# A change to a kernel

A Trainium2 kernel in Tile. Each change is traced through the code before it is run; then its result is given, and at the end why.

## The inputs

From the reference program:

~~~python
D_MODEL = 1024
BATCH = 1
SEQ = 512
DEPTH = 1
ATT_GROUPS = ((128, 1), (512, 4), (2048, 16))
ATT_HEADS_PER_GROUP = 4
ATT_HEADS = ATT_HEADS_PER_GROUP * len(ATT_GROUPS)
ATT_HEAD_DIM = 128
ATT_BLOCK = 128
ATT_W = ATT_HEADS * ATT_HEAD_DIM
ATT_OUT_W = ATT_HEADS_PER_GROUP * ATT_HEAD_DIM
RET_HEADS = 4
RET_QK_DIM = D_MODEL // RET_HEADS
RET_V_DIM = 2 * D_MODEL // RET_HEADS
RET_QK_W = RET_HEADS * RET_QK_DIM
RET_V_W = RET_HEADS * RET_V_DIM
RET_CHUNK = 128
D_FF = 4 * D_MODEL
IN_SPLITS = (ATT_W, ATT_W, ATT_W, RET_QK_W, RET_QK_W, RET_V_W, RET_V_W, D_MODEL, D_MODEL)
IN_W = sum(IN_SPLITS)
EPS = 1e-6
DEPTH_2 = 2
N_A_LAYERS = DEPTH_2 // 2
N_B_LAYERS = DEPTH_2 - N_A_LAYERS
EXPAND = 2
CONV_D = EXPAND * D_MODEL
CONV_WIDTH = 3
N_HEADS = 16
HEAD_DIM = D_MODEL // N_HEADS
N_KV_GROUPS = 4
HEADS_PER_GROUP = N_HEADS // N_KV_GROUPS
ATTN_D = N_HEADS * HEAD_DIM
KV_D = N_KV_GROUPS * HEAD_DIM
N_BRANCH = 3
N_KV_STREAMS = 6
ROT_DIM = HEAD_DIM // 4
N_LOCAL = 2
def setup_inputs(seed=0):
    out = dict(first_inputs(seed))
    for name, value in second_inputs(seed + 1).items():
        if name != "x":
            out[name + "_2"] = value
    return out
def setup_inputs(seed=0):
    import zlib
    import numpy as np
    out = dict(_drawn_inputs(seed))
    spreads = {}
    factors = {'norm1_g': 2.975,
     'q_norm_g': 8.0,
     'k_norm_g': 8.0,
     'ret_gn_g': 7.076,
     'ret_gn_b': 7.146,
     'norm2_g': 2.84,
     'a_norm_2': 21.392,
     'kv_norm_2': 64.0,
     'cmp_pos_k_2': 64.0,
     'cmp_w1_k_2': 27.696,
     'cmp_w2_k_2': 28.568,
     'cmp_pos_v_2': 124.109,
     'b_norm_2': 64.0,
     'final_norm_2': 162.093,
     'w_kv_2': 3.305,
     'cmp_w1_v_2': 8.0,
     'cmp_w2_v_2': 6.757,
     'b_w_in_2': 3.22,
     'b_w_out_2': 3.173}
    for name, (base, spread) in spreads.items():
        noise = np.random.default_rng([zlib.crc32(name.encode()), seed]).standard_normal(out[name].shape)
        drawn = base * np.exp(spread * noise) if base else spread * noise
        out[name] = jnp.asarray(drawn.astype(out[name].dtype))
    for name, factor in factors.items():
        out[name] = (out[name] * factor).astype(out[name].dtype)
    return out
~~~

## The kernel

This version passes the check below. Parts that the changes do not touch are left out, as marked.

~~~python
import math
from collections import deque
from contextlib import ExitStack
import numpy as np
import concourse.bass as bass
import concourse.tile as tile
from concourse import mybir
from concourse._compat import with_exitstack
from concourse.masks import make_identity
F32 = mybir.dt.float32
F32R = mybir.dt.float32r
BF16 = mybir.dt.bfloat16
I32 = mybir.dt.int32
AF = mybir.ActivationFunctionType
ALU = mybir.AluOpType
AX = mybir.AxisListType
PSUM = bass.MemoryType.PSUM
DRAM = bass.MemoryType.DRAM
S = 512
D = 1024
NEG = -1e30
EPS = 1e-6
RS = -1.0 / 8192
RATE = (3.2, 1.7, 1.7, 2.0)
import os
VEC = {}
# ... lines 27 to 31 left out
NVEC = sum(v[1] for v in VEC.values())
class Weights:
    def __init__(self, nc, pool, ahead=1, ahead_dma=2):
        self.nc, self.pool = nc, pool
        self.plan, self.raws, self.ready = [], deque(), deque()
        self.n_dma = self.n_split = self.n_out = 0
        self.ahead, self.ahead_dma = ahead, ahead_dma
        self.todo, self.lazy, self.sub = deque(), False, nc.vector
    def raws_in(self, pool, bufs):
        while self.raws:
            self._split()
        self.raw_pool, self.raw_bufs = pool, bufs
    def _dma(self):
# ... lines 45 to 49 left out
        for j in range(0, nk, kt):
            raw = self.raw_pool.tile([128, 1024], F32, tag="raw", name="raw", bufs=self.raw_bufs)
# ... lines 52 to 61 left out
    def _split(self):
# ... lines 63 to 66 left out
        for j, raw in parts:
            wh, wl = (
                self.pool.tile([128, 1024], F32R, tag=t, name=t, bufs=4)[:, :kt * n].rearrange("p (k c) -> p k c", k=kt)
                for t in ("wh", "wl"))
            def part(k, j=j, raw=raw, wh=wh, wl=wl):
                if gain is None:
                    nc.scalar.activation(wh[:, k], raw[:, k], AF.Copy)
                    self.sub.tensor_sub(wl[:, k], raw[:, k], wh[:, k].bitcast(F32))
                else:
                    gk = gain[:, j + k:j + k + 1]
                    nc.scalar.activation(wh[:, k], raw[:, k], AF.Copy, scale=gk)
                    nc.vector.scalar_tensor_tensor(
                        wl[:, k], raw[:, k], gk, wh[:, k].bitcast(F32), op0=ALU.mult, op1=ALU.subtract)
# ... lines 80 to 88 left out
    def step(self, n=1):
        for _ in range(n):
            if self.todo:
                self.todo.popleft()()
    def get(self):
        self.n_out += 1
        self.step(len(self.todo))
        while self.n_dma < min(self.n_out + self.ahead_dma, len(self.plan)):
            self._dma()
        while self.n_split < min(self.n_out + self.ahead, len(self.plan)):
            self._split()
        return self.ready.popleft()
@with_exitstack
def block_kernel(ctx, tc, I, out):
    nc = tc.nc
    V, A, G, PE = nc.vector, nc.scalar, nc.gpsimd, nc.tensor
    P = 128
    cp = ctx.enter_context(tc.tile_pool(name="cp", bufs=1))
    wp = ctx.enter_context(tc.tile_pool(name="wp", bufs=4))
    st = ctx.enter_context(tc.tile_pool(name="st", bufs=4))
    dr = ctx.enter_context(tc.tile_pool(name="dr", bufs=1, space=DRAM))
    psg = ctx.enter_context(tc.tile_pool(name="psg", bufs=4, space=PSUM))
    psa = ctx.enter_context(tc.tile_pool(name="psa", bufs=1, space=PSUM))
    xin = I["x"][0].rearrange("(t p) d -> p t d", p=P)
    vec = cp.tile([P, NVEC], F32, name="vec")
    A.dma_start(out=vec, in_=I["vecs"])
    ident = cp.tile([P, P], F32, name="ident")
    make_identity(nc, ident)
    def vcol(name, a=None, b=None):
        o, n = VEC[name]
        return vec[:, o + (a or 0):o + (n if b is None else b)]
    ws = Weights(nc, wp)
    bg = deque()
    def tick(n=1):
        for _ in range(n):
            while bg:
                try:
                    next(bg[0])
                    break
                except StopIteration:
                    bg.popleft()
    def finish(gen):
        while gen in bg:
            tick()
    def rsqrt(dst, src, n, by=V):
        a = st.tile([P, 24], F32, tag="rs_a", name="rs_a")[:, :n]
# ... lines 135 to 149 left out
    def split_T(dst_h, dst_l, t, src, gain=None):
        for b in range(2):
            ps = psa.tile([P, 4, P], F32, tag="tr", name="tr", bufs=2)
# ... lines 153 to 159 left out
            else:
                y = rp.tile([P, 4, P], F32, tag="gx", name="gx", bufs=2)
# ... lines 162 to 165 left out
    def norm(src, xs, scale=None, by=V):
        v = st.tile([P, 1], F32, tag="msq", name="msq")
        A.activation(xs, src, AF.Square, scale=1.0 if scale is None else scale, accum_out=v)
        V.tensor_scalar(v, v, 1.0 / D, EPS, op0=ALU.mult, op1=ALU.add)
        r = st.tile([P, 1], F32, tag="rstd", name="rstd")
        rsqrt(r, v, 1, by)
        if scale is not None:
            by.tensor_tensor(r, r, scale, op=ALU.mult)
        V.tensor_scalar(xs, src, r, RS, op0=ALU.mult, op1=ALU.mult)
    late = []
    def arrive(t, xs, gain=None):
        x = cur["x"]
        if t < 2:
            late.append(lambda: split_T(*x, t, xs, gain))
        else:
            split_T(*x, t, xs, gain)
    def mm3(ps, lh, ll, rh, rl, start, stop, check=True):
        PE.matmul(ps, lh, rh, start=start, stop=False, skip_group_check=not check)
        PE.matmul(ps, lh, rl, start=False, stop=False, skip_group_check=not check)
        PE.matmul(ps, ll, rh, start=False, stop=stop, skip_group_check=not check)
    def gemm7(op, evac):
        banks = {}
        for name, o, at_ in (("p1", "a11", "g0"), ("p7", "s3", "g1"), ("p4", "a22", "g1"), ("p5", "s1", "os"),
# ... lines 189 to 191 left out
            if new:
                banks[at_] = [psa.tile([P, 512], F32, tag=at_[i], name="g") if at_ == "os" else
                              psg.tile([P, 512], F32, tag="g", name="g") for i in range(2)]
# ... lines 195 to 201 left out
    def st_unit(w, k0, c0, sums):
        d = {f"w{a + 1}{b + 1}": (w, k0 + 512 * a, 4, [(c0 + 512 * b, 512)], None) for a in range(2) for b in range(2)}
        d.update({n: (sums[n], 0, 4, [(0, 512)], None) for n in sums})
        return [d[n] for n in ("w11", "t3", "t4", "t1", "t2", "w21", "w22")]
    def st_sums(w, k0, c0):
        q = {(a, b): w[k0 + 512 * a:k0 + 512 * a + 512, c0 + 512 * b:c0 + 512 * b + 512]
             for a in range(2) for b in range(2)}
        t = {n: dr.tile([512, 512], F32, name=f"{n}_{len(st_names)}") for n in ("t1", "t2", "t3", "t4")}
        st_names.append(0)
        def put(n, src):
            return lambda: G.dma_start(out=t[n], in_=src)
        def add(n, src):
            return lambda: G.dma_start(out=t[n], in_=src, accum_op=ALU.add)
        return t, [put("t1", q[0, 0]), put("t3", q[0, 1]), add("t1", q[0, 1]), add("t3", q[1, 1]),
                   put("t2", t["t1"]), add("t2", q[1, 1]), put("t4", t["t2"]), add("t4", q[1, 0])]
    def operands(make, hold, first, h, r0, r1, scratch):
        def put(name, src):
            if h == 0:
                hold[name] = [make(name, x) for x in "hl"]
            hi, lo = (x[:, 2 * h:2 * h + 2] for x in hold[name])
            A.activation(hi, src, AF.Copy)
            V.tensor_sub(lo, src, hi.bitcast(F32))
# ... lines 224 to 239 left out
        put("s4", s2)
    def acc7(u, first, last, done, before=False):
        res = cur["res"]
        lo, hi = slice(0, 512), slice(512, 1024)
        def add(dst, ps, op=ALU.add):
            V.tensor_tensor(dst, dst, ps, op=op)
        def add_u(i, u):
            add(res[:, 2 + i, hi], u, ALU.subtract)
            add(res[:, 2 + i, lo], u)
            add(res[:, i, hi], u, ALU.subtract)
# ... lines 250 to 273 left out
    def gemm(xs_mode, xk, nu, evac, pace=1, halves=None):
        banks = [psg.tile([P, 512], F32, tag="g", name="g") for _ in range(4)]
# ... lines 276 to 298 left out
    def job(units, fn):
        ws.plan.extend(units)
        jobs.append(fn)
    def U(w, k0, nk, cols, gain=None, per=4):
        return [(w, k0 + 128 * u, min(per, nk), cols, None if gain is None else vcol(gain, u, u + min(per, nk)))
                for u in range(0, nk, per)]
    xp = ctx.enter_context(tc.tile_pool(name="xp", bufs=1))
    def new_x():
        return (xp.tile([P, 8, S], F32R, tag="xh", name="xh"), xp.tile([P, 8, S], F32R, tag="xl", name="xl"))
    cur = {}
    def xk(k):
        return cur["x"][0][:, k], cur["x"][1][:, k]
    fa, fr = ExitStack(), ExitStack()
    rp = fr.enter_context(tc.tile_pool(name="rp", bufs=1))
    ws.raws_in(rp, 4)
    pa = fa.enter_context(tc.tile_pool(name="pa", bufs=1))
    def page(tag, bufs, dt=F32, shape=(P, 4, S)):
        return pa.tile(list(shape), dt, tag=tag, name=tag, bufs=bufs)
    w_in = I["w_in"][0]
    gq = cp.tile([P, 12], F32, name="gq")
    rg2 = cp.tile([P, 32], F32, name="rg2")
# ... lines 320 to 334 left out
    vdram = {g: dr.tile([S, 512], F32, name=f"vdram{g}") for g in (1, 2)}
    sdram = dr.tile([S, 16], F32, name="sdram")
    wdram = dr.tile([S, 8], F32, name="wdram")
    st12 = cp.tile([P, 4, 16], F32, name="st12")
    st0 = cp.tile([P, 4, 8], F32, name="st0")
    w12 = cp.tile([P, 4, 8], F32, name="w12")
    w0 = cp.tile([P, 4, 4], F32, name="w0")
    def qk_block(g, which, col):
        def run():
            raw = page("rk", 2)
            ssq = st.tile([P, 16], F32, tag="ssq", name="ssq")
            at[which, g] = (raw, ssq)
            def evac(t, ps):
                A.activation(raw[:, t], ps, AF.Copy)
                sq = pa.tile([P, 4, P], F32, tag="s2", name="sq", bufs=8)
                A.activation(sq, ps.rearrange("p (h d) -> p h d", h=4), AF.Square)
                V.tensor_reduce(ssq[:, 4 * t:4 * t + 4], sq, axis=AX.X, op=ALU.add)
            gemm(True, xk, 2, evac, 2)
        job(U(w_in, 0, 8, [(col + g * 512, 512)]), run)
    def v_block(g):
        def run():
# ... lines 356 to 358 left out
            def evac(t, ps):
                if g == 0:
                    A.activation(vp_[:, t], ps, AF.Copy)
                else:
                    tmp = pa.tile([P, 512], F32, tag="s2", name="vtmp", bufs=8)
                    A.activation(tmp, ps, AF.Copy)
                    G.dma_start(out=vd[t * P:(t + 1) * P, :], in_=tmp)
# ... lines 366 to 370 left out
    def s2(shape, name, dt=F32):
        return pa.tile(shape, dt, tag="s2", name=name, bufs=8)
    def attn(g):
        tab = pa.tile([P, 4, 256], F32, tag="tab", name="tab", bufs=1)
        n = 256 if g == 0 else 128
        nc.sync.dma_start(out=tab[:, :, :n], in_=I[f"c_alibi{g}"])
        T = {}
        for which in "kq":
            raw, ssq = at.pop((which, g))
            r = st.tile([P, 16], F32, tag="rk16", name="rk16")
# ... lines 381 to 387 left out
            for h in range(4):
                ps = psa.tile([P, 4, P], F32, tag="tr", name="tr", bufs=2)
# ... lines 390 to 404 left out
        for r in range(4):
# ... lines 406 to 414 left out
            for h0 in range(0, 4, hp):
                ps = psa.tile([P, hp, nk * P], F32, tag="s", name="s")
# ... lines 417 to 427 left out
            po = psa.tile([P, 512], F32, tag="o", name="o")
            for kb in range(nk):
                ps = psa.tile([P, 4, P], F32, tag="tr", name="tr", bufs=2)
# ... lines 431 to 441 left out
    def merge():
        sn = cp.tile([P, 4, 16], F32, name="sn")
        G.dma_start(out=sn, in_=sdram.rearrange("(t p) s -> p t s", p=P))
        wn = cp.tile([P, 4, 8], F32, name="wn")
        e = cp.tile([P, 3, 4, 4], F32, name="e3")
        f = cp.tile([P, 4, 4, 4], F32, name="f3")
# ... lines 448 to 470 left out
        for i in range(4):
            a = o0[:, i].rearrange("p (h d) -> p h d", h=4)
            V.tensor_tensor(a, a, w0[:, i, :, None].to_broadcast([P, 4, P]), op=ALU.mult)
            ps = psa.tile([P, 4, P], F32, tag="tr", name="tr", bufs=2)
# ... lines 475 to 478 left out
        for r in range(4):
# ... lines 480 to 486 left out
            ps = psa.tile([P, 4, P], F32, tag="tr", name="tr", bufs=2)
# ... lines 488 to 500 left out
    def merge_start():
        at["gen"] = merge()
        bg.append(at["gen"])
    job([], merge_start)
    ya = {}
    def gate_a(cb):
        def run():
            y = page("y", 2)
            ya[cb] = y
            gemm(False, xk, 2, lambda i, ps: A.activation(y[:, i], ps, AF.Tanh, scale=0.5), 2)
        job(U(w_in, 0, 8, [(10752 + cb * 512, 512)]), run)
    def proj_a(cb):
        def run():
            finish(at["gen"])
            oah, oal = at["oa"]
            y = ya[cb]
            gemm(False, lambda k: (oah[:, k], oal[:, k]), 1,
                 lambda i, ps: V.scalar_tensor_tensor(y[:, i], y[:, i], 1.0, ps, op0=ALU.add, op1=ALU.mult))
        job(U(I["w_proj_a"][0], 0, 4, [(cb * 512, 512)]), run)
# ... lines 520 to 526 left out
    def sum_some(n, after):
        if sum_steps:
            tiny = rp.tile([P, 64], F32, tag="tiny", name="tiny", bufs=1)
            guard = G.tensor_copy(tiny[:, 0:1], after[:, 0:1])
            with tc.issue_after(guard.ins):
                for _ in range(min(n, len(sum_steps))):
                    sum_steps.popleft()()
    bacc = rp.tile([P, 8, S], F32, tag="res", name="bacc")
    rt = {}
    def split2(hi, lo, ps):
        A.activation(hi, ps, AF.Copy)
        V.tensor_sub(lo, ps, hi.bitcast(F32))
    def ret_qk(h):
        def run():
            hi, lo = page("rk", 2, F32R), page("rk", 2, F32R)
            rt["qk", h] = (hi, lo)
            gemm(False, xk, 2, lambda i, ps: split2(hi[:, i], lo[:, i], ps))
            sum_some(4, hi[:, 0].bitcast(F32))
        job(U(w_in, 0, 8, [(4608 + h * 256, 256), (5632 + h * 256, 256)]), run)
    def ret_v(h):
        def run():
            hi, lo = page("tk", 2, F32R), page("tk", 2, F32R)
            rt["v", h] = (hi, lo)
            gemm(True, xk, 2, lambda i, ps: split2(hi[:, i], lo[:, i], ps))
            sum_some(4, hi[:, 0].bitcast(F32))
            rt["gen", h] = ret(h)
            bg.append(rt["gen", h])
        job(U(w_in, 0, 8, [(6656 + h * 512, 512)]), run)
    def ret(h):
        qh, ql = rt.pop(("qk", h))
        vh, vl = rt.pop(("v", h))
        dec = pa.tile([P, 4, 256], F32, tag="tab", name="dec", bufs=1).rearrange("p a b -> p (a b)")[:, :512]
# ... lines 559 to 561 left out
        for i in range(4):
            n = S - i * P
            ps = psa.tile([P, 512], F32, tag="s", name="s")[:, :n]
# ... lines 565 to 579 left out
        for t in range(4):
            ps = psa.tile([P, 512], F32, tag="os"[t % 2], name="o")
# ... lines 582 to 584 left out
            bs = st.tile([P, 6], F32, tag="bs", name="bs")
            mv = st.tile([P, 2], F32, tag="mv", name="mv")
            V.bn_stats(bs, ps)
            V.bn_aggr(mv, bs)
            rs = st.tile([P, 1], F32, tag="rs", name="rs")
# ... lines 590 to 603 left out
        for f in range(4):
            ps = psa.tile([P, 4, P], F32, tag="tr", name="tr", bufs=2)
# ... lines 606 to 615 left out
    def ret_g(h):
        def run():
            sg = page("o", 3)
            def evac(i, ps):
                A.activation(sg[:, i], ps, AF.Tanh, scale=0.5)
                V.scalar_tensor_tensor(sg[:, i], sg[:, i], 1.0, ps, op0=ALU.add, op1=ALU.mult)
            gemm(False, xk, 2, evac)
            rt["sg", h] = sg
            sum_some(4, sg[:, 0])
        job(U(w_in, 0, 8, [(8704 + h * 512, 512)]), run)
    def proj_b(h):
        def run(cb):
            finish(rt["gen", h])
            oh, ol = rt["o", h]
            def evac(i, ps):
                dst = bacc[:, 4 * cb + i]
                if h == 0:
                    A.activation(dst, ps, AF.Copy)
                else:
                    V.tensor_tensor(dst, ps, dst, op=ALU.add)
                if h == 3 and cb == 0:
                    blend(0, i, rt["th"][:, i])
            gemm(False, lambda k: (oh[:, k], ol[:, k]), 1, evac)
            rt["pb"] = 2 * h + cb
        for cb in range(2):
            job(U(I["w_proj_b"][0], h * 512, 4, [(cb * 512, 512)]), lambda cb=cb: run(cb))
    for cb in range(2):
        gate_a(cb)
# ... lines 644 to 653 left out
    def gate_b(cb):
        def run():
            if cb == 0:
                th = rt["th"] = page("rk", 2)
                gemm(False, xk, 2, lambda i, ps: A.activation(th[:, i], ps, AF.Tanh, scale=0.5))
                return
            def evac(i, ps):
                t = s2([P, 512], "tb")
                A.activation(t, ps, AF.Tanh, scale=0.5)
                blend(1, i, t)
            gemm(False, xk, 2, evac)
        job(U(w_in, 0, 8, [(11776 + cb * 512, 512)]), run)
    def blend(cb, i, t):
        if i == 0:
            ya["hl", cb] = [page(*(("tk", 2), ("o", 3))[cb], F32R) for _ in range(2)]
        hi, lo = ya["hl", cb]
        V.scalar_tensor_tensor(t, t, 1.0, bacc[:, 4 * cb + i], op0=ALU.add, op1=ALU.mult)
        V.tensor_tensor(t, t, ya[cb][:, i], op=ALU.add)
        A.activation(hi[:, i], t, AF.Copy)
        V.tensor_sub(lo[:, i], t, hi[:, i].bitcast(F32))
# ... lines 674 to 676 left out
    def w_out(cb):
        def run():
            if cb == 0:
                cur["res"] = rp.tile([P, 4, D], F32, tag="res", name="res")
                for t in range(4):
                    nc.scalar.dma_start(out=cur["res"][:, t], in_=xin[:, t])
            def evac(t, ps):
                dst = cur["res"][:, t, cb * 512:(cb + 1) * 512]
                V.scalar_tensor_tensor(dst, ps, 0.5, dst, op0=ALU.mult, op1=ALU.add)
                if cb == 1:
                    if t == 0:
                        cur["x"] = new_x()
                    split_T(*cur["x"], t, cur["res"][:, t], "norm2")
            def yk(k):
                hi, lo = ya["hl", k // 4]
                return hi[:, k % 4], lo[:, k % 4]
            gemm(True, yk, 2, evac)
        job(U(I["w_out"][0], 0, 8, [(cb * 512, 512)]), run)
    for cb in range(2):
# ... lines 696 to 698 left out
    def ffn_start():
        fa.close()
        ff["p"] = fb.enter_context(tc.tile_pool(name="pb", bufs=1))
        ff["u"] = fft("u", (P, 2, 512), "u", 1)
        r2 = ff["r2"] = st.tile([P, 4], F32, tag="r2", name="r2")
        for t in range(4):
            v = st.tile([P, 1], F32, tag="msq", name="msq")
            A.activation(fft("xs", (P, D), "r1", 2), cur["res"][:, t], AF.Square, accum_out=v)
            V.tensor_scalar(v, v, 1.0 / D, EPS, op0=ALU.mult, op1=ALU.add)
            V.reciprocal(r2[:, t:t + 1], v)
            V.tensor_scalar(cur["res"][:, t], cur["res"][:, t], v, None, op0=ALU.mult)
    def fft(name, shape, tag, bufs, dt=F32):
        return ff["p"].tile(list(shape), dt, tag=tag, name=name, bufs=bufs)
    job([], ffn_start)
    def operand_tile(pool, bufs):
        return lambda name, x: pool.tile([P, 4, 256], F32R, tag=name + x, name=name,
                                         bufs=bufs if name in ("a11", "s3") else 1)
    def scratch_tile(pool):
        return lambda: pool.tile([P, 2, 256], F32, tag="sT", name="sT", bufs=3)
    def up(b):
        def run():
# ... lines 720 to 722 left out
            def evac(i, ps):
                if b % 2 and i % 2 == 0:
                    ff["r1"] = fft("r1", (P, 2, S), "r1", 2)
                r = ff["r1"][:, i % 2] if b % 2 else ff["r0"][:, i]
                A.activation(r, ps, AF.Relu)
                A.activation(r, r, AF.Square)
                if i % 2:
                    operands(operand_tile(ff["p"], 2), ff[b // 2], b % 2 == 0, i // 2, ff["r0"][:, i - 1:i + 1],
                             ff.get("r1"), scratch_tile(ff["p"]))
            gemm(False, xk, 2, evac, halves="first" if b == 0 else None)
        job(U(I["w_up"][0], 0, 8, [(b * 512, 512)]), run)
    def down(q):
        def run():
            def done(t):
                if t == 2:
                    cur["x"] = new_x()
                if t == 2:
                    ff["xs"] = fft("xs", (P, 2, D), "r0", 1)
                xs = ff["xs"][:, t - 2] if t > 1 else fft("xs", (P, D), "r1", 2)
                norm(cur["res"][:, t], xs, ff["r2"][:, t:t + 1], G)
                arrive(t, xs, "anorm")
                V.tensor_scalar(cur["res"][:, t], cur["res"][:, t], ff["r2"][:, t:t + 1], None, op0=ALU.mult)
            gemm7(lambda name: ff[q][name], acc7(ff["u"], q == 0, q == 3, done, q == 2))
        job(st_unit(I["w_down"][0], q * 1024, 0, sums["down", q]), run)
    up(0), up(1)
# ... lines 748 to 755 left out
    hdram = dr.tile([S, D], F32, name="hdram")
    def conv_start():
        fb.close()
        cv["p"] = fc.enter_context(tc.tile_pool(name="pc", bufs=1))
        cv["u"] = cv["p"].tile([P, 2, 512], F32, name="u")
        cv["taps"] = cv["p"].tile([P, 64], F32, name="taps")
        V.tensor_scalar(cv["taps"][:, :48], vcol("conv"), 0.5, None, op0=ALU.mult)
    job([], conv_start)
    a_in, a_out = I["a_w_in_2"][0], I["a_w_out_2"][0]
    def conv_blocks(j):
        def c_run():
            cv["c", j] = cv["p"].tile([P, 4, S], F32, tag="c", name="c", bufs=3)
            gemm(False, xk, 2, lambda i, ps: A.activation(cv["c", j][:, i], ps, AF.Copy),
                 halves="last" if j == 0 else None)
        def u_run():
            c, taps = cv["c", j], cv["taps"]
            def evac(i, ps):
                vp_ = cv["p"].tile([P, S + 64], F32, tag="vp", name="vp", bufs=2)
                G.memset(vp_[:, 0:2], 0.0)
                V.tensor_mul(vp_[:, 2:S + 2], ps, c[:, i])
                o = 4 * j + i
                A.activation(c[:, i], vp_[:, 2:S + 2], AF.Copy, scale=taps[:, o + 32:o + 33])
                V.scalar_tensor_tensor(c[:, i], vp_[:, 1:S + 1], taps[:, o + 16:o + 17], c[:, i],
                                       op0=ALU.mult, op1=ALU.add)
                V.scalar_tensor_tensor(c[:, i], vp_[:, 0:S], taps[:, o:o + 1], c[:, i], op0=ALU.mult, op1=ALU.add)
            gemm(False, xk, 2, evac)
        def z_run():
            c = cv["c", j]
            def evac(i, ps):
                s = cv["p"].tile([P, S], F32, tag="s", name="s", bufs=2)
                A.activation(s, ps, AF.Tanh, scale=0.5)
                V.scalar_tensor_tensor(s, s, 1.0, ps, op0=ALU.add, op1=ALU.mult)
                G.tensor_mul(c[:, i], c[:, i], s)
            gemm(False, xk, 2, evac)
        def b_run():
            c = cv["c", j]
            if j % 2 == 0:
                cv["y", j // 2] = {}
            def evac(i, ps):
                V.tensor_mul(c[:, i], ps, c[:, i])
                if i % 2:
                    r0 = cv["c", j - j % 2][:, i - 1:i + 1]
                    operands(operand_tile(cv["p"], 1), cv["y", j // 2], j % 2 == 0, i // 2, r0, c[:, i - 1:i + 1],
                             scratch_tile(cv["p"]))
            gemm(False, xk, 2, evac)
        for o, fn in ((2048, c_run), (4096, u_run), (6144, z_run), (0, b_run)):
            if o == 0 and j == 2:
                conv_out(0)
            job(U(a_in, 0, 8, [(o + j * 512, 512)]), fn)
    def conv_out(m):
        def run():
            def done(t):
                if t == 2:
                    cur["x"] = new_x()
                if t % 2 == 0:
                    cv["xs"] = cv["p"].tile([P, 2, D], F32, tag="c", name="xs", bufs=3)
                norm(cur["res"][:, t], cv["xs"][:, t % 2], None, G)
                arrive(t, cv["xs"][:, t % 2])
                nc.scalar.dma_start(out=hdram[t * P:(t + 1) * P, :], in_=cur["res"][:, t])
            gemm7(lambda name: cv["y", m][name], acc7(cv["u"], m == 0, m == 1, done, m == 0))
        job(st_unit(a_out, m * 1024, 0, sums["out", m]), run)
    for j in range(4):
# ... lines 818 to 821 left out
    def nsa_start():
# ... lines 823 to 825 left out
        ws.raw_pool = n_["p"] = fd.enter_context(tc.tile_pool(name="pd", bufs=1))
        cm = n_["cmask"] = n_["p"].tile([P, 4, 32], F32, name="cmask")
        rp_ = n_["rope"] = n_["p"].tile([P, 4, 32], F32, name="rope")
        mk = n_["mask"] = n_["p"].tile([P, P], BF16, name="mask")
        ib = n_["ib"] = n_["p"].tile([P, P], BF16, name="ib")
# ... lines 831 to 837 left out
        n_["v"] = n_["p"].tile([P, 4, 2, 4, P], F32R, name="v")
        load_w1("k")
    def t8(name, shape, dt=F32):
        return n_["p"].tile(list(shape), dt, tag="t8", name=name, bufs=8)
    def t4(name, shape, dt=F32):
        return n_["p"].tile(list(shape), dt, tag="t4", name=name, bufs=3)
    def sm(name, shape, dt=F32):
        return n_["p"].tile(list(shape), dt, tag="p", name=name, bufs=8)
    def ms(name, shape, dt=F32):
        return n_["p"].tile(list(shape), dt, tag="ms", name=name, bufs=3)
    def load_w1(nm):
        n_["w1", nm] = []
        for o in range(2):
            w = t8("w1", (P, 8, 256))
            n_["w1", nm].append(w)
            nc.sync.dma_start(out=w, in_=I[f"cmp_w1_{nm}_2"][o * D:(o + 1) * D, :].rearrange("(i p) h -> p i h", p=P))
    job([], nsa_start)
    w_kv, b_in, b_out = I["w_kv_2"], I["b_w_in_2"][0], I["b_w_out_2"][0]
    def kc_run():
        ev = n_["ev"] = t8("ev", (P, 2, 4, 256))
        def evac(i, ps):
            src = ps.rearrange("p (m two) -> p two m", two=2)
            for e in range(2):
                for o in range(2):
                    dst = ev[64 * o:64 * o + 64, i // 2, 2 * (i % 2) + e]
                    (A.copy if o else V.tensor_copy)(dst, src[64 * e:64 * e + 64, o])
        gemm(False, xk, 2, evac, halves="last")
        bg.append(compress())
    def compress():
        ev = n_["ev"]
        kc = n_["kc"] = n_["p"].tile([P, 4, 2, 32], F32R, name="kc")
        vc = n_["vc"] = n_["p"].tile([P, 4, 2, P], F32, name="vc")
        V.memset(kc.bitcast(F32), 0.0)
        G.memset(vc, 0.0)
        for kv, nm in enumerate("kv"):
# ... lines 873 to 877 left out
            ph = psa.tile([P, 2, 124], F32, tag="o", name="ph")
            for i in range(16):
# ... lines 880 to 883 left out
                for hf in range(2):
                    PE.matmul(ph[:, hf], w1[i // 8][:, i % 8, hf * P:(hf + 1) * P], m.rearrange("p g n -> p (g n)"),
                              start=i == 0 and hf == 0, stop=i == 15 and hf == 1, skip_group_check=True)
                if i % 2:
                    yield
                if i == 7 and kv == 0:
                    load_w1("v")
            a, b = sm("ga", (P, 2, 124)), sm("gb", (P, 2, 124))
            A.activation(a, ph, AF.Square)
            V.tensor_scalar(a, a, 0.044715, 1.0, op0=ALU.mult, op1=ALU.add)
            V.tensor_mul(a, a, ph)
            A.activation(b, a, AF.Tanh, scale=math.sqrt(2.0 / math.pi))
            V.scalar_tensor_tensor(a, b, 1.0, ph, op0=ALU.add, op1=ALU.mult)
            yield
            if kv == 0:
                pk = psa.tile([P, 4, 31], F32, tag="o", name="pk")
                for hf in range(2):
                    PE.matmul(pk.rearrange("p g n -> p (g n)"), w2[:, hf], a[:, hf], start=hf == 0, stop=hf == 1)
                A.activation(kc[:, :, 0, :31], pk, AF.Copy, scale=0.5)
                V.scalar_tensor_tensor(kc[:, :, 1, :31], pk, 0.5, kc[:, :, 0, :31].bitcast(F32),
                                       op0=ALU.mult, op1=ALU.subtract)
            else:
                pv = psa.tile([P, 4, 64], F32, tag="o", name="pv")
# ... lines 907 to 910 left out
                for h in range(4):
                    dst = vc[32 * h:32 * h + 31, :, h // 2, 64 * (h % 2):64 * (h % 2) + 64]
                    if h == 1:
                        A.activation(dst, pv[:31], AF.Copy, scale=0.5)
                    else:
                        V.tensor_scalar(dst, pv[:31], 0.5, None, op0=ALU.mult)
            yield
    def rope(x, t, nh):
        ab = ms("rab", (P, 2, nh, 16))
        a, b = ab[:, 0], ab[:, 1]
        cs = n_["rope"][:, t, None, 0:16].to_broadcast([P, nh, 16])
        sn = n_["rope"][:, t, None, 16:32].to_broadcast([P, nh, 16])
        G.tensor_tensor(a, x[:, :, 0:16], cs, op=ALU.mult)
        G.tensor_tensor(b[:, :, 0:8], x[:, :, 8:16], sn[:, :, 0:8], op=ALU.mult)
        G.tensor_tensor(b[:, :, 8:16], x[:, :, 0:8], sn[:, :, 8:16], op=ALU.mult)
        G.tensor_tensor(x[:, :, 0:16], a, b, op=ALU.add)
    def kv_block(s, pace):
        def run():
            def evac(t, ps):
                k = n_["kr"][:, t, s]
                A.activation(k, ps[:, 0:256], AF.Copy)
                v = ps[:, 256:512].rearrange("p (g d) -> p g d", g=4)
                vh = n_["v"][:, t, s, :, 0:64]
                A.activation(vh, v, AF.Copy)
                V.tensor_sub(n_["v"][:, t, s, :, 64:128], v, vh.bitcast(F32))
                rope(k.rearrange("p (g d) -> p g d", g=4), t, 4)
            gemm(True, xk, 2, evac, pace)
        job(U(w_kv, 0, 8, [(512 + 512 * s, 512)], "kvnorm"), run)
    def gates_run():
        ps = psg.tile([P, 512], F32, tag="g", name="pgate")
        for u in range(2):
            w = ws.get()
            for k in range(4):
                xh_, xl_ = xk(4 * u + k)
                mm3(ps, w[k][0][:, :P], w[k][1][:, :P], xh_, xl_, u == 0 and k == 0, u == 1 and k == 3)
        gt = sm("gt", (48, S))
        A.activation(gt, ps[:48], AF.Tanh, scale=0.5)
        def rest():
            pt = psa.tile([P, 4, 48], F32, tag="tr", name="trg", bufs=2)
            for t in range(4):
                PE.transpose(pt[:, t], gt[:, t * P:(t + 1) * P], ident[:48, :48])
            gates = n_["gates"] = n_["p"].tile([P, 4, 48], F32, name="gates")
            V.tensor_scalar(gates, pt, 1.0, None, op0=ALU.add)
            yield
        bg.append(rest())
        bg.append(cmp_all(0))
    def gate3(t, h0, nh, b):
        return n_["gates"][:, t].rearrange("p (h b) -> p h b", b=3)[:, h0:h0 + nh, b]
    def q_split(dst, ps):
        for o in range(2):
            src = ps[64 * o:64 * o + 64]
            A.activation(dst[o][0:64], src, AF.Copy)
            V.tensor_sub(dst[o][64:128], src, dst[o][0:64].bitcast(F32))
    def q_run():
        n_["q", 0] = t8("q0", (P, 4, 512))
        gemm(True, xk, 2, lambda t, ps: A.activation(n_["q", 0][:, t], ps, AF.Copy, scale=0.125), 2)
    def qT(ps, g, pr, ts):
        for i, t in enumerate(ts):
            PE.transpose(ps[:, i], n_["q", g // 2][:, t, (2 * (g % 2) + pr) * P:(2 * (g % 2) + pr + 1) * P], ident)
    def cmp_all(cb):
# ... lines 971 to 973 left out
        for t in range(4):
            qu = []
            for gg in range(2):
                pq = psa.tile([P, 2, P], F32, tag="tr", name="trq", bufs=2)
                for pr in range(2):
                    qT(pq[:, pr:pr + 1], 2 * cb + gg, pr, [t])
                qu.append(ms("qu", (P, 4, P), F32R))
                q_split([qu[gg][:, o::2] for o in range(2)], pq)
            yield
# ... lines 983 to 985 left out
            ps = psg.tile([P, 8, 2, 32], F32, tag="g", name="sc")
            for gg in range(2):
                for h in range(4):
                    PE.matmul(ps[:, 4 * gg + h].rearrange("p j n -> p (j n)"), qu[gg][:, h],
                              n_["kc"][:, 2 * cb + gg].rearrange("p j n -> p (j n)"), start=True, stop=True)
            p = n_["p"].tile([P, 8, 32], F32, tag="pc", name="pc", bufs=1)
            m = st.tile([P, 8], F32, tag="cm", name="cm")
            d = st.tile([P, 8], F32, tag="cd", name="cd")
# ... lines 994 to 1006 left out
            def done(t=t, p=p):
                pt = psa.tile([P, 2, P], F32, tag="tr", name="trc", bufs=2)
                for gg in range(2):
                    PE.transpose(pt[:, gg], p[:, 4 * gg:4 * gg + 4].rearrange("p h n -> p (h n)"), ident)
                A.copy(n_["pct"][:, t, 2 * cb:2 * cb + 2], pt)
            yield
        done()
    def z_evac(sz, ps):
        A.activation(sz, ps, AF.Tanh, scale=0.5)
        V.scalar_tensor_tensor(sz, sz, 1.0, ps, op0=ALU.add, op1=ALU.mult)
    job(U(w_kv, 0, 8, [(0, 512)], "kvnorm"), kc_run)
# ... lines 1018 to 1021 left out
    def q_fill():
        n_["q", 1] = t8("q1", (P, 4, 512))
        for b in range(2):
            w = ws.get()
            for t in range(4):
                ps = psg.tile([P, 256], F32, tag="g", name="pq")
                for k in range(8):
                    xh_, xl_ = xk(k)
                    sl = slice(t * P, (t + 1) * P)
                    mm3(ps, xh_[:, sl], xl_[:, sl], w[k][0], w[k][1], k == 0, k == 7)
                    if k % 2 and k < 7:
                        yield
                A.activation(n_["q", 1][:, t, b * 256:(b + 1) * 256], ps, AF.Copy, scale=0.125)
                yield
    def z_fill(*bs):
        for b in bs:
            n_["sz", b] = t4("sz", (P, 2, S))
            w = ws.get()
            for f in range(2):
                ps = psg.tile([P, 512], F32, tag="g", name="pz")
# ... lines 1042 to 1049 left out
    def bo_tile(t, cb, w, kk):
        while any((k // 2, t) not in ydone for k in kk):
            yield
        ps = psg.tile([P, 512], F32, tag="g", name="pbo")
        for i, (k, (wh_, wl_)) in enumerate(zip(kk, w)):
            y = n_["y", k // 2][:, :, k % 2, t * P:(t + 1) * P]
            mm3(ps, y[:, 0], y[:, 1], wh_, wl_, i == 0, i == len(kk) - 1)
            if i < len(kk) - 1:
                yield
        dst = cur["res"][:, t, cb * 512:(cb + 1) * 512]
        V.scalar_tensor_tensor(dst, ps, 0.25, dst, op0=ALU.mult, op1=ALU.add)
        yield
    def bo_fill():
        for cb in range(2):
            w = ws.get()
            for t in (3, 2, 1, 0):
                yield from bo_tile(t, cb, w, range(4))
    ydone = set()
    def bo_last():
# ... lines 1069 to 1077 left out
        for t in (3, 2, 1, 0):
            o = t4("o", (P, D))
            src = cur["res"][:, t]
            v = st.tile([P, 2], F32, tag="fsq", name="fsq")
# ... lines 1082 to 1091 left out
            r = st.tile([P, 1], F32, tag="rstd", name="rstd")
            rsqrt(r, v[:, 0:1], 1)
            for cb in range(2):
                half = slice(cb * 512, cb * 512 + 512)
                if t == 0 and cb:
                    V.tensor_scalar(o[:, half], o[:, half], r, None, op0=ALU.mult)
                else:
                    A.activation(o[:, half], o[:, half], AF.Copy, scale=r)
                (nc.sync if t or cb else nc.scalar).dma_start(out=out[0, t * P:(t + 1) * P, half], in_=o[:, half])
    def k_build(g, s):
        if s == 0:
            n_["kh"] = t8("kh", (P, 2, 2, S), F32R)
        kh = n_["kh"]
        k2 = ms("k2", (P, 4, 2, 64))
        G.tensor_copy(k2, n_["kr"][:, :, s, None, g * 64:(g + 1) * 64].to_broadcast([P, 4, 2, 64]))
        ps = psa.tile([P, 4, P], F32, tag="tr", name="trk", bufs=2)
        for t in range(4):
            PE.transpose(ps[:, t], k2[:, t].rearrange("p a b -> p (a b)"), ident)
        ps = ps.rearrange("p t c -> p (t c)")
        A.activation(kh[:, 0, s], ps, AF.Copy)
        V.tensor_sub(kh[:, 1, s], ps, kh[:, 0, s].bitcast(F32))
    def q_build(g, pr):
        if pr == 0:
            n_["qs"] = t8("qs", (P, 4, S), F32R)
        qs = n_["qs"]
        ps = psa.tile([P, 4, P], F32, tag="tr", name="trq", bufs=2)
        qT(ps, g, pr, range(4))
        q_split([qs[:, 2 * pr + o] for o in range(2)], ps.rearrange("p t c -> p (t c)"))
    units = [(g, t, s) for g in range(4) for t in (3, 2, 1, 0) for s in range(2)]
    at_ = {"live": 0}
    later = deque()
    def width(t):
        return 4 >> (0, 1, 2, 2)[t]
    def s_stream():
        for i, (g, t, s) in enumerate(units):
            if t == 3 and s == 0:
                if g == 2:
                    while bg:
                        tick()
                for b in range(2):
                    yield 0
                    q_build(g, b)
                for b in range(2):
                    yield 0
                    k_build(g, b)
            n, hp = (t + 1) * P, width(t)
            qs, kh = n_["qs"], n_["kh"]
            m = st.tile([P, 4], F32, tag="am", name="am")
            d = st.tile([P, 4], F32, tag="ad", name="ad")
            pp = at_[i] = []
            for h0 in range(0, 4, hp):
                yield 1
                ps = psg.tile([P, hp, n], F32, tag="g", name="ps")
                p = sm("p", (P, hp, n))
                for h in range(hp):
                    PE.matmul(ps[:, h, t * P:], n_["ib"], n_["mask"], start=h == 0, stop=False, skip_group_check=True)
                    for j in range(2):
                        PE.matmul(ps[:, h], qs[:, h0 + h, t * P:(t + 1) * P], kh[:, j, s, :n], start=False,
                                  stop=j == 1, skip_group_check=True)
                V.tensor_reduce(m[:, h0:h0 + hp], ps, axis=AX.X, op=ALU.max, negate=True)
                for h in range(hp):
                    A.activation(p[:, h], ps[:, h], AF.Exp, bias=m[:, h0 + h:h0 + h + 1],
                                 accum_out=d[:, h0 + h:h0 + h + 1])
                    pp.append(p[:, h])
            def scale(i=i, pp=pp, d=d, g=g, t=t, s=s, n=n):
                at_["scaled"] = i
                V.reciprocal(d, d)
                V.tensor_tensor(d, d, gate3(t, 4 * g, 4, 1 + s), op=ALU.mult)
                for h in range(4):
                    if h == 1:
                        A.activation(pp[h], pp[h], AF.Copy, scale=d[:, h:h + 1])
                    else:
                        G.tensor_tensor(pp[h], pp[h], d[:, h:h + 1].to_broadcast([P, n]), op=ALU.mult)
            later.append(scale)
    steps = [(i, kb) for i, (g, t, s) in enumerate(units) for kb in range(t + 1)]
    def pT(j):
        i, kb = steps[j]
        g, t, s = units[i]
        assert at_["scaled"] >= i
        pp = at_[i]
        tr = psa.tile([P, 4, P], F32, tag="tr", name="trp", bufs=2)
        for h in range(4):
            PE.transpose(tr[:, 2 * (h % 2) + h // 2], pp[h][:, kb * P:(kb + 1) * P], ident)
        ph = n_["p"].tile([P, 4, P], F32R, tag="ph", name="ph", bufs=2)
        pl = n_["p"].tile([P, 4, P], F32R, tag="pl", name="pl", bufs=2)
        A.activation(ph, tr, AF.Copy)
        if kb == t:
            at_["live"] -= 4 // width(t)
        return ph, pl, tr
    def pv(j, ph, pl):
        i, kb = steps[j]
        g, t, s = units[i]
        v = n_["v"]
        if s == 0 and kb == 0:
            n_["po"] = psa.tile([P, 2, 2, P], F32, tag="so"[t % 2], name="po")
        po = n_["po"]
        for c, x in enumerate((ph, pl)):
            PE.matmul(po.rearrange("p a b c -> p (a b c)"), v[:, kb, s, g], x.rearrange("p a b -> p (a b)"),
                      start=s == 0 and kb == 0 and c == 0, stop=s == 1 and kb == t and c == 1, skip_group_check=True)
        if s == 0 and kb == 0:
            for pr in range(2):
                for o in range(2):
                    PE.matmul(po[64 * o:64 * o + 64, o, pr], n_["vc"][:, g, pr, 64 * o:64 * o + 64],
                              n_["pct"][:, t, g], start=False, stop=False, skip_group_check=True)
        if s == 1 and kb == t:
            later.append(lambda: y_1(g, t, po))
    def y_1(g, t, po):
        sl = slice(t * P, (t + 1) * P)
# ... lines 1200 to 1203 left out
        def y_2():
            for o in range(2):
                own = slice(64 * o, 64 * o + 64)
                V.tensor_tensor(y[own], y[own], po[own, o], op=ALU.add)
            V.tensor_tensor(y, y, n_["sz", g][:, :, sl], op=ALU.mult)
            A.activation(yh, y, AF.Copy)
            def y_3():
                V.tensor_sub(yl, y, yh.bitcast(F32))
                ydone.add((g, t))
            later.append(y_3)
        later.append(y_2)
    def nsa_attn():
        while bg:
            tick()
        ws.lazy, ws.sub = True, G
        fill = deque()
        ss = s_stream()
        want = [next(ss)]
        def s_next(n):
            for _ in range(n):
                if want[0] is None or at_["live"] + want[0] > 8:
                    return
                at_["live"] += want[0]
                want[0] = next(ss, None)
        def more(n=1):
            for _ in range(n):
                while fill:
                    try:
                        next(fill[0])
                        break
                    except StopIteration:
                        fill.popleft()
        def deferred():
            for _ in range(len(later)):
                later.popleft()()
        def enter(g):
            while fill:
                more()
            if g == 0:
                fill.append(z_fill(0, 1))
                fill.append(q_fill())
            if g == 1:
                bg.append(cmp_all(1))
                fill.append(z_fill(2, 3))
            if g == 2:
                n_["x2"] = new_x()
                r = cur["res"] = n_["x2"][1].bitcast(F32).rearrange("p k s -> p (k s)").rearrange(
                    "p (t d) -> p t d", t=4)
                for t in range(4):
                    nc.scalar.dma_start(out=r[:, t], in_=hdram[t * P:(t + 1) * P, :])
                fill.append(bo_fill())
            if g == 3:
                fill.append(bo_last())
            if g < 2:
                n_["y", g] = t8("y", (P, 2, 2, S), F32R)
            else:
                n_["y", g] = n_["x2"][0][:, 4 * (g - 2):4 * (g - 1)].rearrange("p (a b) c -> p a b c", a=2)
        enter(0)
        for _ in range(12):
            s_next(2)
            more(1)
            deferred()
        nxt, g0, acc = None, 0, 0.0
        for j in range(len(steps)):
            if nxt is None:
                nxt = pT(j)
                V.tensor_sub(nxt[1], nxt[2], nxt[0].bitcast(F32))
            cur_ = nxt
            nxt = None
            g = units[steps[j][0]][0]
            if g != g0:
                enter(g)
                g0 = g
            if j + 1 < len(steps):
                nxt = pT(j + 1)
            s_next(2)
            if nxt:
                V.tensor_sub(nxt[1], nxt[2], nxt[0].bitcast(F32))
            deferred()
            ws.step()
            tick()
            acc += RATE[g]
            more(int(acc))
            acc -= int(acc)
            pv(j, cur_[0], cur_[1])
        while later:
            deferred()
        while fill:
# ... lines 1292 to 1306 left out
def _constants():
# ... lines 1308 to 1335 left out
    c = {k: np.ascontiguousarray(v, dtype=f) for k, v in c.items()}
    return c
_INS = [
    "x", "w_in", "w_proj_a", "w_proj_b", "w_out", "w_up", "w_down", "a_w_in_2", "a_w_out_2", "w_kv_2",
    "cmp_w1_k_2", "cmp_w2_k_2", "cmp_w1_v_2", "cmp_w2_v_2", "b_w_in_2", "b_w_out_2", "final_norm_2",
]
def _cols(a):
    return np.ascontiguousarray(a).reshape(-1, 128).T
def _arrays(inputs):
    a = {n: np.ascontiguousarray(inputs[n]) for n in _INS}
    a["vecs"] = np.ascontiguousarray(np.concatenate([
        _cols(inputs["norm1_g"]), _cols(inputs["norm2_g"]), _cols(inputs["a_norm_2"]), _cols(inputs["kv_norm_2"]),
        _cols(inputs["b_norm_2"]), _cols(inputs["q_norm_g"]), _cols(inputs["k_norm_g"]),
        _cols(inputs["ret_gn_g"]), _cols(inputs["ret_gn_b"]), _cols(inputs["a_conv_w_2"]),
        _cols(inputs["cmp_pos_k_2"]), _cols(inputs["cmp_pos_v_2"])], axis=1))
    a.update(_constants())
    return a
def build(nc, arrays):
    I = {n: nc.dram_tensor(f"in_{n}", a.shape, mybir.dt.from_np(a.dtype), kind="ExternalInput").ap()
         for n, a in arrays.items()}
    out = nc.dram_tensor("out_0", (1, S, D), F32, kind="ExternalOutput").ap()
    with tile.TileContext(nc) as tc:
        block_kernel(tc, I, out)
def kernel(**inputs):
    import concourse.bacc as bacc
    from concourse.bass_utils import run_bass_kernel_spmd
    nc = bacc.Bacc("TRN2", target_bir_lowering=False, num_devices=1)
    arrays = _arrays(inputs)
    build(nc, arrays)
    r = run_bass_kernel_spmd(nc, [{f"in_{n}": a for n, a in arrays.items()}], core_ids=[0])
    return r.results[0]["out_0"]
~~~

## The check

Each version is built for the chip and then run in the instruction-level simulator with its race detector on. The run must end, and the outputs must be finite and agree with the reference within bounds. A version can fail by a data race, a semaphore race, a deadlock, NaN or inf, wrong values, a read of memory that it has not written, or a refusal by the build. The simulator fills memory that was never written with NaN and refuses most reads of bytes that still belong to an earlier tile. Tile gives a tile its slot at its first write; tiles of one tag take their slots in the order in which the code first writes them, while other ready work may be reordered; a deadlock over slots is found when the kernel is built. The race detector takes semaphore waits and drains, with what follows from them, as order. Queue order serves between TensorE's matmuls and transposes, except in the row-tile case below; on another engine it does not order a compute instruction's write after an earlier compute instruction's read, whatever the distance. It also counts as data races, when nothing orders them, two engines on one PSUM bank and 32-partition quadrant, reads included; two matmuls from different row tiles of one tiling mode into one bank and quadrant; and two Pool instructions in which different Q7 cores both read or both write the same 16 partitions, the cores being counted from each operand's start partition. A wait on an engine's compute instruction covers its earlier compute instructions. Most reads of SBUF or PSUM bytes last written under another tensor's name are refused, padding included.

## Change 1, to the kernel above

~~~diff
--- before.py
+++ after.py
@@ -1118,7 +1118,7 @@
         qT(ps, g, pr, range(4))
         q_split([qs[:, 2 * pr + o] for o in range(2)], ps.rearrange("p t c -> p (t c)"))
     units = [(g, t, s) for g in range(4) for t in (3, 2, 1, 0) for s in range(2)]
-    at_ = {"live": 0}
+    at_ = {"live": 0, "j": -3}
     later = deque()
     def width(t):
         return 4 >> (0, 1, 2, 2)[t]
@@ -1153,7 +1153,10 @@
                     A.activation(p[:, h], ps[:, h], AF.Exp, bias=m[:, h0 + h:h0 + h + 1],
                                  accum_out=d[:, h0 + h:h0 + h + 1])
                     pp.append(p[:, h])
-            def scale(i=i, pp=pp, d=d, g=g, t=t, s=s, n=n):
+            def scale(i=i, pp=pp, d=d, g=g, t=t, s=s, n=n, put_off=True):
+                if put_off and at_["j"] + 2 < len(steps) and steps[at_["j"] + 2][0] < i:
+                    later.append(lambda: scale(put_off=False))
+                    return
                 at_["scaled"] = i
                 V.reciprocal(d, d)
                 V.tensor_tensor(d, d, gate3(t, 4 * g, 4, 1 + s), op=ALU.mult)
@@ -1270,6 +1273,7 @@
                 V.tensor_sub(nxt[1], nxt[2], nxt[0].bitcast(F32))
             cur_ = nxt
             nxt = None
+            at_["j"] = j
             g = units[steps[j][0]][0]
             if g != g0:
                 enter(g)
~~~

### Trace

1. The diff, in order.
 - Hunk 1: `at_` gains the key `"j"`, starting at -3. No memory is touched.
 - Hunk 2: `scale` gains `put_off=True` and a branch that may append `lambda: scale(put_off=False)` to `later` and return. The work it moves touches `d` (tag "ad"), the `pp` pages (tag "p", 8 slots) and `at_["scaled"]`.
 - Hunk 3: `at_["j"] = j` at each step, before `enter`. Index only.
 No operand, pool tag, shape or PSUM bank is new.

2. Hunk 1: is `steps[at_["j"] + 2]` sound before the loop? The index is -1, which Python takes as the last step, unit 31. `31 < i` is false for every i, so nothing is put off in the twelve opening rounds. There `s_next` spends four zero yields, then the four pages each of units 0 and 1, up to live = 8. `scale` runs at once for both and `at_["scaled"]` becomes 1. No harm from the negative index.

3. Hunks 2 and 3: does a one-round delay come too late for `pT`? In round j the order is `pT(j + 1)`, `s_next(2)`, `deferred()`. A scale put off in round j runs in round j+1, after `pT(j + 2)`. The condition `steps[at_["j"] + 2][0] < i` says that step j+2 belongs to an earlier unit, so `pT(j + 3)` is the first that could need it, and it is traced after that. The intended schedule holds. `deferred` takes `len(later)` once, so an appended lambda does wait for the next round.

4. Which function does the lambda call? `scale` inside it is not a default argument; it is the local name of the generator `s_stream`, rebound by `def scale(...)` at every unit. The defaults `i=i, pp=pp, d=d` belong to each function object, but the lambda looks up the name when it runs. The question becomes whether `s_next` defines another `scale` between the putting off and the call.

5. By hand, group 0. Units 0 to 7 have t = 3,3,2,2,1,1,0,0, steps 0-3, 4-7, 8-10, 11-13, 14-15, 16-17, 18, 19, and pages 4,4,4,4,2,2,1,1.
 - j=2: `pT(3)` frees 4, live 4; two pages of unit 2, live 6.
 - j=3: the two others, live 8; scale 2 is appended. `steps[5][0]` = 1 < 2, put off.
 - j=4: live 8 stops `s_next`; the name is still scale 2, so the lambda calls the right one.
 - j=6, 7: unit 3 likewise; put off at j=7 (`steps[9][0]` = 2 < 3), run correctly at j=8.
 - j=9: `pT(10)` has kb = t = 2, live 4. `s_next(2)` makes both pages of unit 4, live 6, and appends scale 4. `steps[11][0]` = 3 < 4, put off.
 - j=10: `s_next(2)` makes both pages of unit 5, live 8, and rebinds `scale` to unit 5's function. `deferred()` pops unit 4's lambda, which now calls scale 5. It then pops scale 5 itself; `steps[12][0]` = 3 < 5, put off.
 - j=11: `s_next` is stopped at live 8; the lambda calls scale 5 a second time.
 Unit 4 is never scaled.

6. Does the assertion stop this at build time? At `pT(14)` it needs `at_["scaled"] >= 4`, and scale 5 has set 5. It passes silently.

7. What the values become. Unit 4's pages keep raw `exp` values, with neither 1/sum nor gate. Unit 5's `d` is first gate/sum; the second `V.reciprocal(d, d)` and gate product turn it into sum again, so its pages end as p × gate without normalisation. Both go through `pT` into `pv` and the output rows of t = 1.

8. A middle trip repeats it. At j=12 live falls to 4 and `s_next(2)` finishes units 6 and 7 together; `steps[14][0]` = 4, both put off. At j=13 the next yields are unit 8's zeros, so both lambdas call scale 7: unit 6 is unscaled, unit 7 scaled twice. In the last rounds `at_["j"] + 2 < len(steps)` closes the putting off.

9. Could it be order instead? The repeated in-place writes of `d` and `pp` are traced accesses on V, G and A, for which Tile makes the waits, and they are traced before the reading `pT`. All bytes have been written by `Exp` with its `accum_out`. No race or unwritten read follows.

10. Could it be NaN? Only if a gate, tanh + 1, is exactly 0, since the second reciprocal would then give inf and inf × 0. That depends on input values; the lines that fill the gate weights are left out. The raw exponentials are at most about 1 and finite.

11. Weighing: the missing normalisation of units 4 and 6 and the double scaling of 5 and 7 occur on every schedule, being fixed while tracing. The forecast is finite but wrong outputs, with NaN from a saturated gate as the lesser possibility.

Verdict before the run: it gives wrong values (chance of passing: 3 in 100).

### Result

The version produced NaN or inf.

~~~text
NonfiniteError: ad_13784 has 245 nonfinite elements, 47.8515625%
~~~

## Trying a fix

Steps 4, 5 and 8 found the rebound name, step 10 this outcome: `ad_13784` is a `d` tile, and 245 of its 128 × 4 = 512 values are nonfinite, likely saturated gates. Capturing `scale` inside its body is too late at j=12; its own arguments can be passed instead.

~~~diff
--- before.py
+++ after.py
@@ -1156,5 +1156,5 @@
             def scale(i=i, pp=pp, d=d, g=g, t=t, s=s, n=n, put_off=True):
                 if put_off and at_["j"] + 2 < len(steps) and steps[at_["j"] + 2][0] < i:
-                    later.append(lambda: scale(put_off=False))
+                    later.append(lambda: scale(i, pp, d, g, t, s, n, False))
                     return
                 at_["scaled"] = i
~~~

Whichever unit's function the name finds, the body is the same and now works on the postponed unit's arguments, so every `d` is inverted once. The delay remains one round, before the first `pT` that reads the pages. At most two yields of `s_next` fall within that round, so four "ad" slots should suffice, and the queue keeps `at_["scaled"]` rising. A small risk remains that the changed order of Pool instructions exposes a race that the NaN hid. Chance of passing: 91 in 100.

The patched version passed the check.

The run confirms that the message is gone and that the changed order of Pool instructions met no race in the simulator; the chip stays unsettled. The patch cures the fault: `scale(i, pp, d, g, t, s, n, False)` hands the postponed unit's own tiles to a shared body. It adds no wait by hand, and the delay of one round remains. "Likely saturated gates" rests on left-out lines, and no run printed the gates.

## Why change 1 failed

The deciding rule is Python's late binding, a rule of the language and not of the chip: a free name in a lambda is looked up at the call, while a function's parameters belong to that call. Before change 1, `later.append(scale)` stored the function object itself, which `deferred` called once, whatever `def scale(...)` bound later. A chip would be harmed too: the wrong calls are fixed while tracing, so units 4 and 6 stay unnormalised whatever the gates (not run).

The trace in hindsight. Steps 4 to 6 found the cause, and their numbers hold. Step 7 went wrong: "turn it into sum again" cancels the gate, which assumes that it is not 0. Step 10 saw the case, then left it to input values and omitted lines, and step 11 ranked it below wrong values.

Printed code pointed the other way. `V.tensor_scalar(gates, pt, 1.0, None, op0=ALU.add)` after `A.activation(gt, ps[:48], AF.Tanh, scale=0.5)` makes 0 reachable, and the inputs list `'b_norm_2': 64.0` and `'b_w_in_2': 3.22`, factors that would make saturation plausible if they feed the gates; the lines that say so are left out. One such gate in a doubly scaled unit is enough, and units 5 and 7 of the first group alone hold 2 × 512 entries. NaN turns up on the way, before any output can be compared.

The patched version has neither the unscaled units nor the double scaling.

To carry over. When a change puts off a call through a lambda, check that the function's name is not rebound between that function's own `def` and the call, or that the call passes its own arguments. When an in-place reciprocal may run twice, try a factor of exactly 0 before forecasting finite values.
